# A change to a kernel

A Trainium2 kernel in raw Bass. Each change is traced through the code before it is run; then its result is given, and at the end why.

## The inputs

From the reference program:

~~~python
D_MODEL = 1024
BATCH = 1
SEQ = 512
DEPTH = 1
D_MIX = D_MODEL
HEAD_DIM = 64
ATTN_WIDTH = D_MIX // 2
CONV_WIDTH = D_MIX - ATTN_WIDTH
N_HEADS = ATTN_WIDTH // HEAD_DIM
N_KV_HEADS = 2
GQA_GROUP = N_HEADS // N_KV_HEADS
KV_WIDTH = N_KV_HEADS * HEAD_DIM
N_CONV_GROUPS = CONV_WIDTH // HEAD_DIM
WINDOW = 128
CONV_K = 3
IN_WIDTH = ATTN_WIDTH + 2 * KV_WIDTH + 3 * CONV_WIDTH
N_KEYS = 128
N_EXPERTS = N_KEYS * N_KEYS
PEER_HEADS = 8
PEER_TOPK = 16
D_KEY = 256
D_HALF = D_KEY // 2
PEER_CHUNK = 128
EPS = 1e-6
NEG = -1e30
DEPTH_2 = 2
N_MIXERS = 2
MLA_HEADS = 8
MLA_Q_LORA = 256
MLA_KV_LORA = 256
MLA_NOPE = 128
MLA_ROPE = 64
MLA_V = 128
ROPE_THETA = 10000.0
Q_BLOCK = 128
HGRN_HEADS = 8
HGRN_DK = D_MODEL // HGRN_HEADS
HGRN_DV = D_MODEL // HGRN_HEADS
HGRN_CHUNK = 64
D_FF = ((8 * D_MODEL // 3 + 255) // 256) * 256
D_PLE = 256
LN_EPS = 1e-5
RMS_EPS = 1e-6
DEEPNORM_ALPHA = (2 * DEPTH_2) ** 0.25
DEEPNORM_BETA = (8 * DEPTH_2) ** -0.25
_drawn_inputs = setup_inputs
def setup_inputs(seed=0):
    out = dict(first_inputs(seed))
    for name, value in second_inputs(seed + 1).items():
        if name != "x":
            out[name + "_2"] = value
    return out
def setup_inputs(seed=0):
    import zlib
    import numpy as np
    out = dict(_drawn_inputs(seed))
    spreads = {}
    factors = {'norm1_g': 3.454,
     'b_in': 3.007,
     'attn_sinks': 8.0,
     'attn_out_g': 5.021,
     'conv_out_g': 5.349,
     'b_out': 4.044,
     'norm2_g': 4.016,
     'final_g': 3.237,
     'mla_q_norm_2': 8.0,
     'mla_kv_norm_2': 8.0,
     'hgrn_lb_logits_2': 8.0,
     'hgrn_out_norm_2': 5.839}
    for name, (base, spread) in spreads.items():
        noise = np.random.default_rng([zlib.crc32(name.encode()), seed]).standard_normal(out[name].shape)
        drawn = base * np.exp(spread * noise) if base else spread * noise
        out[name] = __import__('jax').numpy.asarray(drawn.astype(out[name].dtype))
    for name, factor in factors.items():
        out[name] = (out[name] * factor).astype(out[name].dtype)
    return out
~~~

## The kernel

This version passes the check below. Parts that the changes do not touch are left out, as marked.

~~~python
import numpy as np
import concourse.bass as bass
from concourse import mybir
from contextlib import ExitStack
F32 = mybir.dt.float32
F32R = mybir.dt.float32r
U32 = mybir.dt.uint32
I32 = mybir.dt.int32
ALU = mybir.AluOpType
ACT = mybir.ActivationFunctionType
AX = mybir.AxisListType.X
PLANES = 74
P = 128
T = 512
D = 1024
KC = D // P
TB = T // P
RING = 4
SPLIT = 2
BLOCKS = 8
HEADS = 8
HD = 64
NKEY = 128
# ... lines 24 to 28 left out
FF = 22
# ... lines 30 to 32 left out
CH = 64
NCH = T // CH
LEVELS = 6
PARTS = [("w_in", 18), ("w_v", 1), ("w_out", 8), ("w_query", 16), ("keys", 2), ("up", NKEY), ("down", NKEY)]
# ... lines 37 to 43 stand in the diff
for _name, _n in PARTS:
    FIRST[_name] = NTILES
# ... lines 46 to 52 stand in the diff
for _name, _n in PRODUCTS:
# ... lines 54 to 65 stand in the diff
for _name, _n in NORMS:
    NSQ[_name] = _s0
    _s0 += _n
# ... lines 69 to 71 left out
SPL = {}
_n0 = 0
for _name, _n in SPLITS:
    SPL[_name] = _n0
    _n0 += _n
# ... lines 77 to 83 stand in the diff
        ("kv_norm", 2), ("lb", 16), ("out_norm", 8), ("ln_mix_g", 16), ("ln_mix_b", 16), ("ln_ffn_g", 16),
        ("ln_ffn_b", 16), ("inv_freq", 1), ("sin_sign", 1)]
COL = {}
_c = 0
for _name, _n in COLS:
# ... lines 89 to 93 left out
def build(nc, stream, ada_w, x_in, params, positions, ple_in, out, gate_map, gelu_map):
    with ExitStack() as ctx:
        def sb(name, shape, dt=F32):
            return ctx.enter_context(nc.sbuf_tensor(name, shape, dt))
        def sem(name):
            return ctx.enter_context(nc.semaphore(name))
        ps = ctx.enter_context(nc.psum_tensor("ps", [P, 8, T], F32))
        ring = [sb(f"ring{i}", [P, BLOCKS, P]) for i in range(RING)]
        whi = [sb(f"whi{i}", [P, BLOCKS, P], F32R) for i in range(SPLIT)]
        wlo = [sb(f"wlo{i}", [P, BLOCKS, P], F32R) for i in range(SPLIT)]
# ... lines 104 to 108 left out
        parts = {name: [overlay(f"{name}_{side}", first, n, F32R) for side, first in zip(("hi", "lo"), PARTS_AT[name])]
# ... lines 110 to 112 left out
        gated = overlay("gated", HFF, 2, F32)
        A = sb("A", [P, PLANES, T])
        par = sb("par", [P, NCOLS])
# ... lines 116 to 122 stand in the diff
        win_mask = sb("win_mask", [P, 2 * P])
        diag_mask = sb("diag_mask", [P, P])
        level_mask = sb("level_mask", [P, LEVELS, P])
        scan_keep = sb("scan_keep", [P, T])
        small = sb("small", [P, 96])
        eps = sb("eps", [P, 2])
        early_root = sb("early_root", [P, len(NORMS)])
        dec = sb("dec", [P, HEADS, NCH])
        weights_loaded = [sem(f"weights_loaded{i}") for i in range(RING)]
# ... lines 132 to 137 left out
        hi_ready = sem("hi_ready")
        lo_ready = sem("lo_ready")
        tiles_started = sem("tiles_started")
        product_ready = sem("product_ready")
        bank_free = sem("bank_free")
# ... lines 143 to 158 left out
        scaled_ready = sem("scaled_ready")
# ... lines 160 to 197 left out
        forget_in = sem("forget_in")
        log_ready = sem("log_ready")
        cum_ready = sem("cum_ready")
        decay_in = sem("decay_in")
        decay_ready = sem("decay_ready")
# ... lines 203 to 208 stand in the diff
        pair_ready = sem("pair_ready")
# ... lines 210 to 218 stand in the diff
        block = ctx.enter_context(nc.Block())
        def col(name, j=0, n=1):
            return par[:, COL[name] + j:COL[name] + j + n]
        def plane(i):
            return A[:, i, :]
        class Steps:
            def __init__(self, eng, s):
                self.eng, self.sem, self.n = eng, s, 0
            def do(self, ins):
                ins.then_inc(self.sem, 1)
                self.n += 1
                return self.n
            def wait(self, n=None):
                self.eng.wait_ge(self.sem, self.n if n is None else n)
        SHIFT1, SCALE1, GATE1, SHIFT2, SCALE2, GATE2 = range(0, 48, 8)
        def ada_col(part, j=0, n=1):
            return ada[:, part + j:part + j + n]
        ADA_FIRST, ADA_RING, ADA_ROWS = 24, 0, (56, 58)
# ... lines 237 to 243 left out
        GS1, LB, OMLB = 0, 8, 16
# ... lines 245 to 258 left out
        hot2, hot1 = (hots[:, a, :].rearrange("p (s i) -> p s i", s=4) for a in range(2))
        routed = accf[:, 1664:2048].rearrange("p (a t) -> p a t", a=3)
# ... lines 261 to 276 stand in the diff
        def sm(unit, c, n=1):
            return small[:, 64 + 16 * (unit % 2) + c:64 + 16 * (unit % 2) + c + n]
# ... lines 279 to 285 stand in the diff
        @block.tensor
        def _(pe):
            mm = nc.tensor.matmul
            def tile_in(tile, i=0):
                pe.wait_ge(split_ready, i + tile + 1)
                return whi[tile % SPLIT], wlo[tile % SPLIT]
            def three(out_, left, right, start, stop):
                (lh, ll), (rh, rl) = left, right
                first = mm(out_, lh, rh, start=start, stop=False)
                mm(out_, lh, rl, start=False, stop=False)
                return first, mm(out_, ll, rh, start=False, stop=stop)
            def by_token(tiles, operand, kb, p0):
                pe.wait_ge(bank_free, 2 + p0)
                for k in range(kb):
                    wh, wl = tile_in(FIRST[tiles] + k)
# ... lines 301 to 310 left out
            def linear(name, operand, kb=8, tiles=None, first=0, count=None, mean_of=None):
# ... lines 312 to 333 left out
                loops = n // per
                if mean_of:
                    def mean(j, i=0):
                        pe.wait_ge(residual_ready, i * per + RES[mean_of] + j + 1)
# ... lines 338 to 343 left out
                    with pe.Fori(2, loops) as i:
                        some(t0, p0, i, per)
                        mean(-2, i)
                        mean(-1, i)
# ... lines 348 to 356 stand in the diff
                else:
                    some(t0, p0, 0, n, EASED)
            def sums(name):
# ... lines 360 to 363 left out
                for j in range(k):
                    c = NSQ[name] + j
                    pe.wait_ge(sq_ready, c + 1)
                    out_, left = ps[:, 2 + g % 2, :], ones[:]
                    if name in PACKED:
                        out_, left = ps[0:32, 2 + g % 2, :], PACKED[name][:, 28 - 4 * j:60 - 4 * j]
                    mm(out_, left, plane(NORM[name][0] + c % 4), start=j == 0, stop=j == k - 1).then_inc(sq_used, 1)
            def spread(name):
                pe.wait_ge(rstd_ready, NUMBER[name] + 1)
# ... lines 373 to 382 stand in the diff
                tiles, loaded, value = ada_group(g)
                pe.wait_ge(loaded, value)
# ... lines 385 to 391 left out
            def ada_columns(part):
                pe.wait_ge(row_ready, part + 1)
                if part:
                    pe.wait_ge(ada_ready, part)
# ... lines 396 to 599 left out
            def ffn_and_ple(i):
                linear(f"ffn_in{i}", f"mix{i}")
                linear(f"ffn_down{i}", f"ff{i}", kb=FF, mean_of=f"ffn{i}")
                sums(f"ffn{i}")
# ... lines 604 to 672 stand in the diff
        @block.scalar
        def _(act):
            fn = nc.scalar.activation
            def take(name, j, out_, func=ACT.Copy, **kw):
                p = PROD[name] + j
                act.wait_ge(product_ready, p + 1)
                fn(out_, ps[:, p % 2, :], func, **kw).then_inc(bank_free, 1)
            def norm(name, src, ready, width, eps):
# ... lines 681 to 693 left out
            def high(name, src, ready, func=ACT.Copy, **kw):
                for j in range(dict(SPLITS)[name]):
                    ready(j)
                    fn(hi(name, j), src(j), func, **{k: x(j) for k, x in kw.items()}).then_inc(hi_ready, 1)
# ... lines 698 to 889 left out
            def take_values(name, at, first):
                for j in range(2 * TB):
                    act.wait_ge(product_ready, PROD[name] + at + j + 1)
                    fn(A[:, first + 4 * (j % 2):first + 4 * (j % 2) + 4, j // 2 * P:j // 2 * P + P],
                       ps[:, j, :].rearrange("p (h e) -> p h e", h=4), ACT.Copy).then_inc(bank_free, 1)
# ... lines 895 to 927 left out
            def ffn_and_ple(f):
# ... lines 929 to 931 left out
                with act.Fori(0, FF // 2) as i:
                    for j in range(2):
                        p = PROD[f"ffn_in{f}"] + 2 * j
                        act.wait_ge(product_ready, i * 4 + p + 1)
                        fn(plane(SG + j), ps[:, p % 2, :], ACT.Silu).then_inc(bank_free, 1)
                        act.wait_ge(product_ready, i * 4 + p + 2)
                        fn(plane(UU + j), ps[:, (p + 1) % 2, :], ACT.Copy).then_inc(bank_free, 1)
                        act.wait_ge(ff_ready, i * 2 + FF * f + j + 1)
                        fn(parts[f"ff{f}"][0][:, bass.ds(i * 2 + j, 1), :], gated[:, j:j + 1, :], ACT.Copy)\
                            .then_inc(hi_ready, 1)
# ... lines 942 to 944 left out
                high(f"p{f}", lambda j: plane(PRAW + j), lambda j: act.wait_ge(p_loaded, 16 * (f + 1)))
                for j in range(KC):
                    take(f"ple_gate{f}", j, plane(TMPG + j), ACT.Sigmoid)
                for j in range(KC):
# ... lines 949 to 989 stand in the diff
        @block.vector
        def _(dve):
            v = nc.vector
            own = Steps(dve, dve_step)
            def taken(name, j):
                dve.wait_ge(bank_free, 2 + PROD[name] + j + 1)
            def inverse(name):
                dve.wait_ge(root_ready, NUMBER[name] + 1)
                r = A[0:32 if name in PACKED else P, NORM[name][1], :]
                v.reciprocal(r, r).then_inc(rstd_ready, 1)
            def scaled(name, j, src, gain, dst):
                if name in PACKED:
                    rstd = ps[:, 4 + j % 2, :]
                    dve.wait_ge(spread_ready, KC * list(PACKED).index(name) + j + 1)
                else:
                    rstd = plane(NORM[name][1])
                    dve.wait_ge(rstd_ready, NUMBER[name] + 1)
                v.scalar_tensor_tensor(out=dst, in0=src, scalar=gain, in1=rstd, op0=ALU.mult, op1=ALU.mult)\
                    .then_inc(scaled_ready, 1)
            def low(name, j, src, shift=None):
                dve.wait_ge(hi_ready, SPL[name] + j + 1)
                h = hi(name, j).bitcast(F32)
                if shift is None:
                    ins = v.tensor_tensor(lo(name, j), src, h, ALU.subtract)
                else:
                    ins = v.scalar_tensor_tensor(out=lo(name, j), in0=src, scalar=shift, in1=h, op0=ALU.add,
                                                 op1=ALU.subtract)
                ins.then_inc(lo_ready, 1)
            def behind(n, step, then):
                for j in range(n + 1):
                    if j < n:
                        step(j)
                    if j:
                        then(j - 1)
# ... lines 1024 to 1368 left out
            def ffn_and_ple(f):
                layer_norm(f"mix{f}", "ln_mix_g", "ln_mix_b")
                ff_hi, ff_lo = parts[f"ff{f}"]
                with dve.Fori(0, FF // 2) as i:
                    for j in range(2):
# ... lines 1374 to 1376 left out
                        v.tensor_tensor(ff_lo[:, bass.ds(i * 2 + j, 1), :], gated[:, j:j + 1, :],
                                        ff_hi[:, bass.ds(i * 2 + j, 1), :].bitcast(F32), ALU.subtract)\
                            .then_inc(lo_ready, 1)
# ... lines 1380 to 1385 left out
                def add_ple(j):
                    taken(f"ple_proj{f}", j)
                    own.do(v.tensor_tensor(plane(TMPP + j), plane(TMPP + j), plane(TMPG + j), ALU.mult))
                    own.wait()
                    v.tensor_tensor(X[:, j, :], X[:, j, :], plane(TMPP + j), ALU.add).then_inc(residual_ready, 1)
# ... lines 1391 to 1474 stand in the diff
        def _(pool):
            g = nc.gpsimd
            own = Steps(pool, pool_step)
            def select(ap, op, fill, base, pattern, mult):
# ... lines 1479 to 1485 stand in the diff
            own.do(g.memset(diag_mask[:], 0.0))
            own.do(g.memset(level_mask[:], 0.0))
            own.do(g.memset(scan_keep[:], 1.0))
# ... lines 1489 to 1496 stand in the diff
            own.wait()
            select(ident[:], ALU.not_equal, 1.0, 0, [[-1, P]], 1)
# ... lines 1499 to 1511 left out
            def split(slot, n, i=0):
                raw, h, rest = ring[slot], whi[slot % SPLIT], wlo[slot % SPLIT]
                pool.wait_ge(weights_loaded[slot], i * 16 + 16 * (n // RING + 1))
                if n >= SPLIT:
                    pool.wait_ge(tiles_started, i * RING + n - SPLIT + 2)
                pool.sem_inc(split_begun, 1)
                g.tensor_scalar(h[:], raw[:], 1.0, 0.0, ALU.mult, ALU.add).then_inc(whi_ready, 1)
                pool.wait_ge(whi_ready, i * RING + n + 1)
                g.tensor_tensor(rest[:], raw[:], h[:].bitcast(F32), ALU.subtract).then_inc(split_ready, 1)
            def split_tiles(n0, n1):
                loops = (n1 - n0) // RING
                with pool.Fori(0, loops) as i:
                    for n in range(n0, n0 + RING):
                        split(n % RING, n, i)
                for n in range(n0 + loops * RING, n1):
# ... lines 1527 to 1547 stand in the diff
            def load_ada(g):
                tiles, loaded, _ = ada_group(g)
                sp.dma_start(tiles, ada_w[4 * g:4 * g + 4].rearrange("k p n -> p k n")).then_inc(loaded, 16)
# ... lines 1551 to 1556 left out
            def refill(n, i=0):
                sp.wait_ge(split_ready, i * RING + n - RING + 1)
                sp.dma_start(ring[n % RING][:], stream[bass.ds(i * RING + n, 1)].rearrange("a p b n -> (a p) b n"))\
                    .then_inc(weights_loaded[n % RING], 16)
            def refills(n0, n1):
                loops = (n1 - n0) // RING
# ... lines 1563 to 1582 left out
def blocks(w):
    w = np.asarray(w)
    k, n = w.shape
    return w.reshape(k // P, P, n // P, P).transpose(0, 2, 1, 3)
def by_output(w, pad=0):
    b = blocks(w).transpose(1, 0, 2, 3)
    if pad:
        b = np.concatenate([b, np.zeros((b.shape[0], pad, P, P), b.dtype)], axis=1)
    return b.reshape(-1, P, P)
def columns(v, n=None):
    return np.asarray(v).reshape(-1, P).T
def kernel(**inputs):
# ... lines 1595 to 1597 left out
    parts = {}
# ... lines 1599 to 1619 left out
    for i in range(2):
        w = a["ffn_w_in_2"][i].reshape(D, 2, FF, P).transpose(0, 2, 1, 3).reshape(D, -1)
        parts[f"ffn_in{i}"] = by_output(w)
        parts[f"ffn_down{i}"] = by_output(a["ffn_w_down_2"][i], pad=24 - FF)
# ... lines 1624 to 1632 stand in the diff
    freq = (10000.0 ** (-np.arange(0, 64, 2, dtype=np.float32) / np.float32(64))).astype(np.float32)
    sign = np.repeat([-1.0, 1.0], 32)
    cols = dict(
# ... lines 1636 to 1640 left out
        out_norm=columns(a["hgrn_out_norm_2"]), ln_mix_g=columns(a["ln_mix_g_2"]), ln_mix_b=columns(a["ln_mix_b_2"]),
# ... lines 1642 to 1661 left out
~~~

## The check

Each version is built for the chip and then run in the instruction-level simulator with its race detector on. The run must end, and the outputs must be finite and agree with the reference within bounds. A version can fail by a data race, a semaphore race, a deadlock, NaN or inf, wrong values, a read of memory that it has not written, or a refusal by the build. The simulator fills memory that was never written with NaN and refuses most reads of bytes that still belong to an earlier tile. The race detector takes semaphore waits and drains, with what follows from them, as order. Queue order serves between TensorE's matmuls and transposes, except in the row-tile case below; on another engine it does not order a compute instruction's write after an earlier compute instruction's read, whatever the distance. It also counts as data races, when nothing orders them, two engines on one PSUM bank and 32-partition quadrant, reads included; two matmuls from different row tiles of one tiling mode into one bank and quadrant; and two Pool instructions in which different Q7 cores both read or both write the same 16 partitions, the cores being counted from each operand's start partition. A wait on an engine's compute instruction covers its earlier compute instructions. Most reads of SBUF or PSUM bytes last written under another tensor's name are refused, padding included.

## Change 1, to the kernel above

~~~diff
--- before.py
+++ after.py
@@ -37,7 +37,7 @@
 PARTS += [("dqkv", 6), ("uq", 4), ("uv", 2), ("uk", 2), ("w_o", 8)]
 for _i in range(2):
     if _i:
-        PARTS += [("hgrn_in", 16), ("hgrn_v", 8), ("hgrn_gate", 8), ("hgrn_o", 8)]
+        PARTS += [("hgrn", 32), ("hgrn_o", 8)]
     PARTS += [(f"ffn_in{_i}", 2 * FF), (f"ffn_down{_i}", 24), (f"ple_gate{_i}", 8), (f"ple_proj{_i}", 2)]
 FIRST = {}
 NTILES = 0
@@ -46,7 +46,7 @@
     NTILES += _n
 PRODUCTS = [("w_in", 19), ("w_out", 8), ("w_query", 16), ("keys", 16), ("up", NKEY)]
 PRODUCTS += [("dqkv", 6), ("uq", 16), ("uv", 8), ("uk", 8), ("w_o", 8), ("ffn_in0", 2 * FF), ("ffn_down0", 8),
-             ("ple_gate0", 8), ("ple_proj0", 8), ("hgrn_in", 32), ("hgrn_o", 8), ("ffn_in1", 2 * FF),
+             ("ple_gate0", 8), ("ple_proj0", 8), ("hgrn", 32), ("hgrn_o", 8), ("ffn_in1", 2 * FF),
              ("ffn_down1", 8), ("ple_gate1", 8), ("ple_proj1", 8)]
 PROD = {}
 _p = 0
@@ -54,12 +54,11 @@
     PROD[_name] = _p
     _p += _n
 NORMS = [("norm1", KC), ("heads", KC), ("norm2", KC), ("final", KC), ("cq", 2), ("ckv", 2), ("mix0", KC), ("ffn0", KC),
-         ("hgrn", HEADS), ("mix1", KC), ("ffn1", KC)]
+         ("mix1", KC), ("ffn1", KC)]
 SUMMED = dict(NORMS)
 EASED = {}
-for _name, _at in (("uv", 0), ("hgrn_in", 16)):
-    for _q in range(2):
-        EASED[PROD[_name] + _at + 8 + _q] = 2 + PROD[_name] + _at + (PROD[_name] + _at + _q) % 2 + 1
+for _q in range(2):
+    EASED[PROD["uv"] + 8 + _q] = 2 + PROD["uv"] + (PROD["uv"] + _q) % 2 + 1
 NUMBER = {_name: _i for _i, (_name, _) in enumerate(NORMS)}
 NSQ = {}
 _s0 = 0
@@ -77,7 +76,7 @@
 PARTS_AT = dict(mixed=(32, 36), norm1=(0, 8), mix=(0, 8), norm2=(0, 8), x_mla=(0, 8),
                 cq=(32, 36), ckv=(34, 38),
                 o_mla=(24, 32), mix0=(0, 8), ff0=(22, 44), ffn0=(22, 30), p0=(58, 60), x_hgrn=(0, 8),
-                o_hgrn=(24, 32), mix1=(0, 8), ff1=(22, 44), ffn1=(22, 30), p1=(58, 60))
+                o_hgrn=(56, 64), mix1=(0, 8), ff1=(22, 44), ffn1=(22, 30), p1=(58, 60))
 HFF = 20
 COLS = [("c", 8), ("b_ada", 48), ("norm1_g", 8), ("b_in", 18), ("b_v", 1), ("sinks", 8), ("conv_w", 12),
         ("attn_out_g", 4), ("conv_out_g", 4), ("b_out", 8), ("norm2_g", 8), ("final_g", 8), ("q_norm", 2),
@@ -116,7 +115,6 @@
         ada = sb("ada", [P, 48])
         cs = sb("cs", [P, 8])
         ones = sb("ones", [P, P])
-        pick_plane = sb("pick_plane", [P, 60])
         pick_halves = sb("pick_halves", [P, 60])
         ident = sb("ident", [P, P])
         iota = sb("iota", [P, P])
@@ -203,6 +201,12 @@
         khat_ready = sem("khat_ready")
         kt_ready = sem("kt_ready")
         kt_taken = sem("kt_taken")
+        vt_ready = sem("vt_ready")
+        vt_taken = sem("vt_taken")
+        hsq_ready = sem("hsq_ready")
+        hsum_ready = sem("hsum_ready")
+        hroot_ready = sem("hroot_ready")
+        hrstd_ready = sem("hrstd_ready")
         gap_ready = sem("gap_ready")
         gap_exp = sem("gap_exp")
         level_ready = sem("level_ready")
@@ -210,9 +214,7 @@
         masked_ready = sem("masked_ready")
         intra_ready = sem("intra_ready")
         intra_taken = sem("intra_taken")
-        inter_ready = sem("inter_ready")
         delta_ready = sem("delta_ready")
-        inter_added = sem("inter_added")
         state_ready = sem("state_ready")
         gated_ready = sem("gated_ready")
         stored = sem("stored")
@@ -261,16 +263,22 @@
         DOWN, COS, SIN, ANG, POS, CQN, CKN, QN, QR, QS, KN, VM, OM = 16, 64, 65, 66, 71, 27, 29, 40, 48, 52, 56, 0, 8
         MPROBS, MPT = (64, 66), (68, 70)
         TMPO, CENTER, SG, UU, TMPD, TMPG, TMPP, PRAW = 40, 56, 16, 18, 0, 40, 48, 66
-        HQ, HLF, HK, HV, HGT, HG, HKH, HKT, HO, HM, HE, HMASK = 16, 24, 32, 40, 48, 56, 64, 8, 64, 72, 0, 4
-        STATES = [A[:, first:first + 2, :].rearrange("p a t -> p (a t)").rearrange("p (h e) -> p h e", h=HEADS)
-                  for first in (6, 4)]
+        HQ, HLF, HK, HVF, HG, HKH, HKT, HV, HGT, HE, HM, HMASK = 16, 18, 20, 22, 24, 26, 27, 28, 30, 32, 44, 46
+        HSTATE, HO, HSQ, HRS = 48, 52, 54, 55
+        FORGET, VALUE, OUT_GATE, QUERY = range(4)
+        SLOTS = 8
+        def two(first, h):
+            return plane(first + h % 2)
+        def states(h, c):
+            first = HSTATE + 2 * (h % 2) + c // 4
+            return A[:, first, c % 4 * P:c % 4 * P + P]
         def hi(name, j):
             return parts[name][0][:, j, :]
         def lo(name, j):
             return parts[name][1][:, j, :]
         NORM = {}
         NORM.update(norm1=(68, 72), heads=(68, 16), norm2=(68, 72), final=(68, 72),
-                    cq=(68, 72), ckv=(68, 73), mix0=(68, 72), ffn0=(68, 72), hgrn=(0, 16), mix1=(68, 72),
+                    cq=(68, 72), ckv=(68, 73), mix0=(68, 72), ffn0=(68, 72), mix1=(68, 72),
                     ffn1=(68, 72))
         AFTER = {"mix0": "mla", "ffn0": "ffn0", "mix1": "hgrn", "ffn1": "ffn1"}
         eps_col = {1e-6: eps[:, 0:1], 1e-5: eps[:, 1:2]}
@@ -279,7 +287,7 @@
         LN = {"mix0": 0, "ffn0": 1, "mix1": 2, "ffn1": 3}
         spread_halves = A[0:32, PQ:PQ + 2, :].rearrange("p a (j m) -> p (a j) m", m=P)
         SCALED = NSQ
-        PACKED = {"heads": pick_halves, "hgrn": pick_plane}
+        PACKED = {"heads": pick_halves}
         RES = {"w_out": 0, "peer": 8, "mla": 16, "ffn0": 24, "ple0": 32, "hgrn": 40, "ffn1": 48, "ple1": 56}
         WIN_ORDER = (0, 2, 1, 3)
         UNITS = 8
@@ -348,9 +356,7 @@
                     mean(KC - 2)
                     mean(KC - 1).then_inc(mean_ready, 1)
                 elif loops > 1:
-                    if p0 in EASED:
-                        some(t0, p0, 0, per, EASED)
-                    with pe.Fori(int(p0 in EASED), loops) as i:
+                    with pe.Fori(0, loops) as i:
                         some(t0, p0, i, per)
                     if n > loops * per:
                         some(t0 + loops * body, p0 + loops * per, 0, n - loops * per)
@@ -373,10 +379,7 @@
                 for j in range(SUMMED[name]):
                     if j >= 2:
                         pe.wait_ge(scaled_ready, SCALED[name] + j - 1)
-                    left = spread_halves[:, j, :]
-                    if name == "hgrn":
-                        left = ident[0:32, 4 * j:4 * j + 1].broadcast_to([32, P])
-                    mm(ps[:, 4 + j % 2, :], left, A[0:32, NORM[name][1], :], start=True, stop=True)\
+                    mm(ps[:, 4 + j % 2, :], spread_halves[:, j, :], A[0:32, NORM[name][1], :], start=True, stop=True)\
                         .then_inc(spread_ready, 1)
             def ada_sum(g):
                 part = g // 2
@@ -604,69 +607,93 @@
                 linear(f"ple_gate{i}", f"ffn{i}")
                 linear(f"ple_proj{i}", f"p{i}", kb=2)
             ffn_and_ple(0)
-            linear("hgrn_in", "x_hgrn", count=16)
-            by_token("hgrn_v", "x_hgrn", KC, PROD["hgrn_in"] + 16)
-            linear("hgrn_in", "x_hgrn", tiles="hgrn_gate", first=24, count=8)
-            for h in range(HEADS):
-                pe.wait_ge(khat_ready, h + 1)
-                if h >= 2:
-                    pe.wait_ge(kt_taken, h - 1)
+            def hgrn_linear(h, s):
+                part, half = divmod(s, 2)
+                t, p = FIRST["hgrn"] + 4 * h + part, PROD["hgrn"] + 4 * h + part
+                for k in range(4 * half, 4 * half + 4):
+                    if k == 0:
+                        tile_in(t)
+                        pe.wait_ge(bank_free, p + 1)
+                    if h == 0 and part == 0:
+                        pe.wait_ge(lo_ready, SPL["x_hgrn"] + k + 1)
+                    wh, wl = (x[t % SPLIT][:, k, :] for x in (whi, wlo))
+                    begun, last = three(ps[:, p % 2, :], (wh, wl), (hi("x_hgrn", k), lo("x_hgrn", k)), k == 0,
+                                        k == KC - 1)
+                    if k == 0:
+                        begun.then_inc(tiles_started, 1)
+                    if k == KC - 1:
+                        last.then_inc(product_ready, 1)
+            def hgrn_turn(bank, src):
                 for tb in range(TB):
-                    last = nc.tensor.transpose(ps[:, 2 + h % 2, tb * P:(tb + 1) * P], A[:, HKH + h, tb * P:(tb + 1) * P],
-                                               ident[:])
-                last.then_inc(kt_ready, 1)
-            def pairs(u):
-                h, lv = divmod(u, LEVELS + 1)
+                    r = slice(tb * P, (tb + 1) * P)
+                    last = nc.tensor.transpose(ps[:, bank, r], src[:, r], ident[:])
+                return last
+            def hgrn_pairs(h, lv):
+                u = h * (LEVELS + 1) + lv
                 if lv < LEVELS:
                     pe.wait_ge(level_ready, h * LEVELS + lv + 1)
                     k_ap = q_ap = plane(HM + (h * LEVELS + lv) % 2)
                 else:
-                    k_ap, q_ap = plane(HK + h), plane(HQ + h)
+                    k_ap, q_ap = two(HK, h), two(HQ, h)
                 if u >= 2:
                     pe.wait_ge(masked_ready, u - 1)
                 for tb in range(TB):
                     r = slice(tb * P, (tb + 1) * P)
                     last = mm(ps[:, 6 + u % 2, r], k_ap[:, r], q_ap[:, r], start=True, stop=True)
                 last.then_inc(pair_ready, 1)
-            n_units = HEADS * (LEVELS + 1)
-            pe.wait_ge(kt_taken, HEADS)
-            pairs(0)
-            for u in range(n_units):
-                h, lv = divmod(u, LEVELS + 1)
-                if u + 1 < n_units:
-                    pairs(u + 1)
-                pe.wait_ge(masked_ready, u + 1)
-                if lv == 0 and h >= 2:
-                    pe.wait_ge(intra_taken, h - 1)
+            def hgrn_delta(h, c0, c1, bank):
+                if h:
+                    pe.wait_ge(state_ready, (NCH - 1) * h)
+                for c in range(c0, c1):
+                    r = slice(64 * (c % 2), 64 * (c % 2) + 64)
+                    w = slice((c // 2) * P, (c // 2) * P + P)
+                    last = mm(ps[:, bank, (c - c0) * P:(c - c0) * P + P], A[r, HKT, w], A[r, HV + h % 2, w],
+                              start=True, stop=True)
+                last.then_inc(delta_ready, 1)
+            def hgrn_out(h):
+                pe.wait_ge(masked_ready, (LEVELS + 1) * (h + 1))
+                if h:
+                    pe.wait_ge(intra_taken, h)
                 for tb in range(TB):
                     r = slice(tb * P, (tb + 1) * P)
-                    last = mm(ps[:, 4 + h % 2, r], A[:, HV + h, r], A[:, HMASK + u % 2, r], start=lv == 0 and tb == 0,
-                              stop=lv == LEVELS, skip_group_check=True)
+                    mm(ps[:, 4, r], two(HV, h)[:, r], two(HMASK, h)[:, r], start=tb == 0, stop=False,
+                       skip_group_check=True)
+                for c in range(1, NCH):
+                    pe.wait_ge(state_ready, (NCH - 1) * h + c)
+                    r = slice(c * CH, (c + 1) * CH)
+                    last = mm(ps[:, 4, r], states(h, c - 1), two(HLF, h)[:, r], start=False, stop=c == NCH - 1,
+                              skip_group_check=True)
                 last.then_inc(intra_ready, 1)
-            def chunk_delta(c):
-                if c >= 2:
-                    pe.wait_ge(state_ready, HEADS * (c - 1))
-                r = slice(64 * (c % 2), 64 * (c % 2) + 64)
-                w = slice((c // 2) * P, (c // 2) * P + P)
-                for h in range(HEADS):
-                    last = mm(ps[:, 2 + 2 * (c % 2) + h // 4, (h % 4) * P:(h % 4) * P + P], A[r, HKT + h, w],
-                              A[r, HV + h, w], start=True, stop=True)
-                last.then_inc(delta_ready, 1)
-            pe.wait_ge(intra_taken, HEADS)
-            chunk_delta(0)
-            chunk_delta(1)
-            for c in range(1, NCH):
-                if c >= 3:
-                    pe.wait_ge(inter_added, c - 2)
-                pe.wait_ge(state_ready, HEADS * c)
-                for h in range(HEADS):
-                    last = mm(ps[:, 6 + c % 2, h * CH:(h + 1) * CH], STATES[(c - 1) % 2][:, h, :],
-                              A[:, HLF + h, c * CH:(c + 1) * CH], start=True, stop=True)
-                last.then_inc(inter_ready, 1)
-                if c + 1 < NCH - 1:
-                    chunk_delta(c + 1)
-            sums("hgrn")
-            spread("hgrn")
+            for i in range(HEADS + 2):
+                a, b, c = i, i - 1, i - 2
+                for s in range(SLOTS):
+                    if a < HEADS:
+                        hgrn_linear(a, s)
+                    if c >= 0:
+                        if s == 0:
+                            hgrn_out(c)
+                        if s == 2:
+                            pe.wait_ge(hsq_ready, c + 1)
+                            if b < HEADS:
+                                pe.wait_ge(vt_taken, b + 1)
+                            mm(ps[:, 2, :], ones[:], plane(HSQ), start=True, stop=True).then_inc(hsum_ready, 1)
+                    if 0 <= b < HEADS:
+                        if s == 0:
+                            pe.wait_ge(khat_ready, b + 1)
+                            if b >= 2:
+                                pe.wait_ge(hroot_ready, b - 1)
+                            hgrn_turn(2, plane(HKH)).then_inc(kt_ready, 1)
+                        if s == 1:
+                            pe.wait_ge(bank_free, 2 + PROD["hgrn"] + 4 * b + VALUE + 1)
+                            pe.wait_ge(kt_taken, b + 1)
+                            hgrn_turn(2, plane(HVF)).then_inc(vt_ready, 1)
+                        if s == 2:
+                            pe.wait_ge(vt_taken, b + 1)
+                            hgrn_delta(b, 0, 4, 3)
+                        if s == 3:
+                            hgrn_delta(b, 4, 7, 5)
+                        if s >= 1:
+                            hgrn_pairs(b, s - 1)
             linear("hgrn_o", "o_hgrn", mean_of="hgrn")
             sums("mix1")
             ffn_and_ple(1)
@@ -949,41 +976,68 @@
                     take(f"ple_proj{f}", j, plane(TMPP + j))
             ffn_and_ple(0)
             high("x_hgrn", lambda j: X[:, j, :], lambda j: act.wait_ge(residual_ready, RES["ple0"] + j + 1))
-            for j in range(8):
-                take("hgrn_in", j, plane(HQ + j), ACT.Silu)
-            for j in range(8):
-                p = PROD["hgrn_in"] + 8 + j
-                act.wait_ge(product_ready, p + 1)
-                fn(plane(HLF + j), ps[:, p % 2, :], ACT.Sigmoid)
-                fn(plane(HK + j), ps[:, p % 2, :], ACT.Sigmoid, scale=-1.0).then_inc(bank_free, 1)
-            for h in range(HEADS):
-                act.wait_ge(forget_in, h + 1)
-                fn(plane(HLF + h), plane(HLF + h), ACT.Ln).then_inc(log_ready, 1)
-            for h in range(HEADS):
-                act.wait_ge(cum_ready, h + 1)
-                fn(plane(HLF + h), plane(HG + h), ACT.Exp).then_inc(decay_ready, 1)
-                act.wait_ge(decay_in, h + 1)
-                fn(plane(HKH + h), plane(HKH + h), ACT.Exp).then_inc(decay_ready, 1)
-            ends = A[:, HG:HG + 8, :].rearrange("p h (c t) -> p h c t", c=NCH)[:, :, :, CH - 1]
-            fn(dec[:], ends, ACT.Exp).then_inc(decay_ready, 1)
-            take_values("hgrn_in", 16, HV)
-            for j in range(8):
-                take("hgrn_in", 24 + j, plane(HGT + j), ACT.Silu)
-            for h in range(HEADS):
-                act.wait_ge(kt_ready, h + 1)
-                fn(plane(HKT + h), ps[:, 2 + h % 2, :], ACT.Copy).then_inc(kt_taken, 1)
-            for h in range(HEADS):
-                for lv in range(LEVELS):
-                    e = h * LEVELS + lv
-                    act.wait_ge(gap_ready, e + 1)
-                    fn(plane(HE + e % 4), plane(HE + e % 4), ACT.Exp).then_inc(gap_exp, 1)
-                if h:
-                    act.wait_ge(intra_ready, (LEVELS + 1) * h)
-                    fn(plane(HO + h - 1), ps[:, 4 + (h - 1) % 2, :], ACT.Copy).then_inc(intra_taken, 1)
-            act.wait_ge(intra_ready, (LEVELS + 1) * HEADS)
-            fn(plane(HO + HEADS - 1), ps[:, 4 + (HEADS - 1) % 2, :], ACT.Copy).then_inc(intra_taken, 1)
-            norm("hgrn", lambda j: plane(HO + j), lambda j: act.wait_ge(inter_added, NCH - 1), P, 1e-6)
-            high("o_hgrn", lambda j: plane(HO + j), lambda j: act.wait_ge(gated_ready, j + 1))
+            for i in range(HEADS + 3):
+                a, b, c, d = i, i - 1, i - 2, i - 3
+                if 0 <= b < HEADS:
+                    if b >= 2:
+                        act.wait_ge(pair_ready, (LEVELS + 1) * (b - 1))
+                    take("hgrn", 4 * b + QUERY, two(HQ, b), ACT.Silu)
+                    act.wait_ge(kt_ready, b + 1)
+                    if b:
+                        act.wait_ge(delta_ready, 2 * b)
+                    fn(plane(HKT), ps[:, 2, :], ACT.Copy).then_inc(kt_taken, 1)
+                if 0 <= c < HEADS:
+                    act.wait_ge(intra_ready, c + 1)
+                    if c >= 2:
+                        act.wait_ge(lo_ready, SPL["o_hgrn"] + c - 1)
+                    fn(two(HO, c), ps[:, 4, :], ACT.Copy)
+                    if c:
+                        act.wait_ge(hsum_ready, c)
+                    fn(plane(HSQ), ps[:, 4, :], ACT.Square).then_inc(hsq_ready, 1)
+                    act.sem_inc(intra_taken, 1)
+                if 0 <= b < HEADS:
+                    act.wait_ge(vt_ready, b + 1)
+                    if b >= 2:
+                        act.wait_ge(intra_ready, b - 1)
+                    fn(two(HV, b), ps[:, 2, :], ACT.Copy).then_inc(vt_taken, 1)
+                if 0 <= d < HEADS:
+                    act.wait_ge(gated_ready, d + 1)
+                    fn(hi("o_hgrn", d), two(HO, d), ACT.Copy).then_inc(hi_ready, 1)
+                if a < HEADS:
+                    p = PROD["hgrn"] + 4 * a + FORGET
+                    act.wait_ge(product_ready, p + 1)
+                    if a >= 2:
+                        act.wait_ge(intra_ready, a - 1)
+                        act.wait_ge(pair_ready, (LEVELS + 1) * (a - 1))
+                    fn(two(HLF, a), ps[:, p % 2, :], ACT.Sigmoid)
+                    fn(two(HK, a), ps[:, p % 2, :], ACT.Sigmoid, scale=-1.0).then_inc(bank_free, 1)
+                if 0 <= c < HEADS:
+                    act.wait_ge(hsum_ready, c + 1)
+                    if c:
+                        act.wait_ge(gated_ready, c)
+                    fn(plane(HRS), ps[:, 2, :], ACT.Sqrt, scale=1.0 / P, bias=eps_col[1e-6]).then_inc(hroot_ready, 1)
+                if a < HEADS:
+                    act.wait_ge(forget_in, a + 1)
+                    fn(two(HLF, a), two(HLF, a), ACT.Ln).then_inc(log_ready, 1)
+                    if a:
+                        act.wait_ge(vt_ready, a)
+                    take("hgrn", 4 * a + VALUE, plane(HVF))
+                    act.wait_ge(cum_ready, a + 1)
+                    fn(two(HLF, a), two(HG, a), ACT.Exp).then_inc(decay_ready, 1)
+                    act.wait_ge(decay_in, a + 1)
+                    fn(plane(HKH), plane(HKH), ACT.Exp).then_inc(decay_ready, 1)
+                    ends = two(HG, a).rearrange("p (c t) -> p c t", c=NCH)[:, :, CH - 1]
+                    if a:
+                        act.wait_ge(state_ready, (NCH - 1) * a)
+                    fn(dec[:, a, :], ends, ACT.Exp).then_inc(decay_ready, 1)
+                    for lv in range(LEVELS):
+                        e = a * LEVELS + lv
+                        act.wait_ge(gap_ready, e + 1)
+                        x = plane(HE + e % (2 * LEVELS))
+                        fn(x, x, ACT.Exp).then_inc(gap_exp, 1)
+                    if a >= 2:
+                        act.wait_ge(gated_ready, a - 1)
+                    take("hgrn", 4 * a + OUT_GATE, two(HGT, a), ACT.Silu)
             for j in range(KC):
                 take("hgrn_o", j, plane(TMPO + j))
             ffn_and_ple(1)
@@ -1391,84 +1445,124 @@
                 behind(KC, add_ple, lambda j: low("x_hgrn", j, X[:, j, :]) if f == 0 else None)
             residual("w_o", TMPO)
             ffn_and_ple(0)
-            for h in range(HEADS):
-                taken("hgrn_in", 8 + h)
-                lf = plane(HLF + h)
+            def by_level(ap, lv):
+                return ap.rearrange("p (b two m) -> p b two m", two=2, m=2 ** lv)
+            def by_block(ap):
+                return ap.rearrange("p (b t) -> p b t", b=TB)
+            def forget(h):
+                taken("hgrn", 4 * h + FORGET)
+                lf, k = two(HLF, h), two(HK, h)
                 own.do(v.tensor_scalar(lf, lf, small[:, OMLB + h:OMLB + h + 1], small[:, LB + h:LB + h + 1], ALU.mult,
                                        ALU.add))
-                own.do(v.tensor_scalar(plane(HK + h), plane(HK + h), small[:, OMLB + h:OMLB + h + 1], None, ALU.mult))
+                own.do(v.tensor_scalar(k, k, small[:, OMLB + h:OMLB + h + 1], None, ALU.mult))
                 own.wait()
                 v.tensor_scalar(lf, lf, 2.0 ** -63, None, ALU.max).then_inc(forget_in, 1)
-            for h in range(HEADS):
+            def cumulate(h):
                 dve.wait_ge(log_ready, h + 1)
-                v.tensor_tensor_scan(plane(HG + h), scan_keep[:], plane(HLF + h), 0.0, ALU.mult, ALU.add)\
+                if h >= 2:
+                    dve.wait_ge(gap_ready, LEVELS * (h - 1))
+                v.tensor_tensor_scan(two(HG, h), scan_keep[:], two(HLF, h), 0.0, ALU.mult, ALU.add)\
                     .then_inc(cum_ready, 1)
+            def to_end(h):
                 dve.wait_ge(cum_ready, h + 1)
-                g4 = plane(HG + h).rearrange("p (c t) -> p c t", c=NCH)
-                v.tensor_tensor(plane(HKH + h).rearrange("p (c t) -> p c t", c=NCH),
-                                g4[:, :, CH - 1:CH].broadcast_to([P, NCH, CH]), g4, ALU.subtract)\
-                    .then_inc(decay_in, 1)
-            for h in range(HEADS):
-                dve.wait_ge(decay_ready, 2 * h + 2)
-                own.do(v.tensor_tensor(plane(HLF + h), plane(HLF + h), plane(HQ + h), ALU.mult))
-                v.tensor_tensor(plane(HKH + h), plane(HKH + h), plane(HK + h), ALU.mult).then_inc(khat_ready, 1)
-            def by_level(ap, lv):
-                return ap.rearrange("p (b two m) -> p b two m", two=2, m=2 ** lv)
-            def make_level(e):
-                h, lv = divmod(e, LEVELS)
+                if h:
+                    dve.wait_ge(kt_ready, h)
+                g4 = two(HG, h).rearrange("p (c t) -> p c t", c=NCH)
+                v.tensor_tensor(plane(HKH).rearrange("p (c t) -> p c t", c=NCH),
+                                g4[:, :, CH - 1:CH].broadcast_to([P, NCH, CH]), g4, ALU.subtract).then_inc(decay_in, 1)
+            def decayed_key(h):
+                dve.wait_ge(decay_ready, 3 * h + 2)
+                v.tensor_tensor(plane(HKH), plane(HKH), two(HK, h), ALU.mult).then_inc(khat_ready, 1)
+            def decayed_query(h):
+                own.do(v.tensor_tensor(two(HLF, h), two(HLF, h), two(HQ, h), ALU.mult))
+            def make_level(h, lv):
+                e = h * LEVELS + lv
+                if lv == 0:
+                    taken("hgrn", 4 * h + QUERY)
                 dve.wait_ge(gap_exp, e + 1)
                 if e >= 2:
-                    last_unit = ((e - 2) // LEVELS) * (LEVELS + 1) + (e - 2) % LEVELS
-                    dve.wait_ge(pair_ready, last_unit + 1)
-                m, x = by_level(plane(HM + e % 2), lv), by_level(plane(HE + e % 4), lv)
-                v.tensor_tensor(m[:, :, 1, :], x[:, :, 1, :], by_level(plane(HQ + h), lv)[:, :, 1, :], ALU.mult)
-                v.tensor_tensor(m[:, :, 0, :], x[:, :, 0, :], by_level(plane(HK + h), lv)[:, :, 0, :], ALU.mult)\
+                    dve.wait_ge(pair_ready, (e - 2) // LEVELS * (LEVELS + 1) + (e - 2) % LEVELS + 1)
+                m, x = by_level(plane(HM + e % 2), lv), by_level(plane(HE + e % (2 * LEVELS)), lv)
+                v.tensor_tensor(m[:, :, 1, :], x[:, :, 1, :], by_level(two(HQ, h), lv)[:, :, 1, :], ALU.mult)
+                v.tensor_tensor(m[:, :, 0, :], x[:, :, 0, :], by_level(two(HK, h), lv)[:, :, 0, :], ALU.mult)\
                     .then_inc(level_ready, 1)
-            def mask_pairs(u):
-                h, lv = divmod(u, LEVELS + 1)
+            def keep_pairs(h, lv):
+                u = h * (LEVELS + 1) + lv
                 mask = level_mask[:, lv, :] if lv < LEVELS else ident[:]
                 dve.wait_ge(pair_ready, u + 1)
-                if u >= 2:
-                    dve.wait_ge(intra_ready, u - 1)
-                v.tensor_tensor(plane(HMASK + u % 2).rearrange("p (b t) -> p b t", b=TB),
-                                ps[:, 6 + u % 2, :].rearrange("p (b t) -> p b t", b=TB),
-                                mask.unsqueeze(1).broadcast_to([P, TB, P]), ALU.mult).then_inc(masked_ready, 1)
-            make_level(0)
-            for u in range(HEADS * (LEVELS + 1)):
-                h, lv = divmod(u, LEVELS + 1)
-                if lv != LEVELS - 1 and h * LEVELS + lv + (lv < LEVELS) < HEADS * LEVELS:
-                    make_level(h * LEVELS + lv + (lv < LEVELS))
-                mask_pairs(u)
-            ov = A[:, HO:HO + 8, :]
-            def update_state(c):
-                dve.wait_ge(delta_ready, c + 1)
-                if c:
-                    dve.wait_ge(state_ready, HEADS * c)
-                if c >= 2:
-                    dve.wait_ge(inter_ready, c - 1)
-                for h in range(HEADS):
-                    d = ps[:, 2 + 2 * (c % 2) + h // 4, (h % 4) * P:(h % 4) * P + P]
-                    new = STATES[c % 2][:, h, :]
+                pairs, kept = by_block(ps[:, 6 + u % 2, :]), by_block(two(HMASK, h))
+                if lv == 0:
+                    if h >= 2:
+                        dve.wait_ge(intra_ready, h - 1)
+                    ins = v.tensor_tensor(kept, pairs, mask.unsqueeze(1).broadcast_to([P, TB, P]), ALU.mult)
+                else:
+                    dve.wait_ge(masked_ready, u)
+                    ins = v.copy_predicated(kept, mask.bitcast(U32).unsqueeze(1).broadcast_to([P, TB, P]), pairs)
+                ins.then_inc(masked_ready, 1)
+            def update_states(h, c0, c1, bank):
+                dve.wait_ge(delta_ready, 2 * h + (1 if c0 == 0 else 2))
+                dve.wait_ge(decay_ready, 3 * h + 3)
+                if c0 == 0 and h >= 2:
+                    dve.wait_ge(intra_ready, h - 1)
+                for c in range(c0, c1):
+                    d = ps[:, bank, (c - c0) * P:(c - c0) * P + P]
                     if c == 0:
-                        v.tensor_copy(new, d).then_inc(state_ready, 1)
+                        v.tensor_copy(states(h, 0), d).then_inc(state_ready, 1)
                     else:
-                        v.scalar_tensor_tensor(out=new, in0=STATES[(c - 1) % 2][:, h, :], scalar=dec[:, h, c:c + 1],
-                                               in1=d, op0=ALU.mult, op1=ALU.add).then_inc(state_ready, 1)
-            update_state(0)
-            for c in range(1, NCH):
-                if c < NCH - 1:
-                    update_state(c)
-                dve.wait_ge(inter_ready, c)
-                o_c = ov[:, :, c * CH:(c + 1) * CH]
-                v.tensor_tensor(o_c, o_c, ps[:, 6 + c % 2, :].rearrange("p (h t) -> p h t", h=HEADS), ALU.add)\
-                    .then_inc(inter_added, 1)
-            inverse("hgrn")
-            dve.wait_ge(inter_added, NCH - 1)
+                        dve.wait_ge(state_ready, (NCH - 1) * h + c)
+                        v.scalar_tensor_tensor(out=states(h, c), in0=states(h, c - 1), scalar=dec[:, h, c:c + 1], in1=d,
+                                               op0=ALU.mult, op1=ALU.add).then_inc(state_ready, 1)
+            def invert_root(h):
+                dve.wait_ge(hroot_ready, h + 1)
+                v.reciprocal(plane(HRS), plane(HRS)).then_inc(hrstd_ready, 1)
+            def normed(h):
+                dve.wait_ge(hrstd_ready, h + 1)
+                own.do(v.scalar_tensor_tensor(out=two(HO, h), in0=two(HO, h), scalar=col("out_norm", h), in1=plane(HRS),
+                                              op0=ALU.mult, op1=ALU.mult))
             def gate_output(h):
-                scaled("hgrn", h, plane(HO + h), col("out_norm", h), plane(HO + h))
-                dve.wait_ge(scaled_ready, SCALED["hgrn"] + h + 1)
-                v.tensor_tensor(plane(HO + h), plane(HO + h), plane(HGT + h), ALU.mult).then_inc(gated_ready, 1)
-            behind(HEADS, gate_output, lambda h: low("o_hgrn", h, plane(HO + h)))
+                taken("hgrn", 4 * h + OUT_GATE)
+                own.wait()
+                v.tensor_tensor(two(HO, h), two(HO, h), two(HGT, h), ALU.mult).then_inc(gated_ready, 1)
+            for i in range(HEADS + 3):
+                a, b, c, d = i, i - 1, i - 2, i - 3
+                if 0 <= d < HEADS:
+                    gate_output(d)
+                if 0 <= b < HEADS:
+                    make_level(b, 0)
+                    make_level(b, 1)
+                    decayed_query(b)
+                if 0 <= d < HEADS:
+                    low("o_hgrn", d, two(HO, d))
+                if 0 <= b < HEADS:
+                    keep_pairs(b, 0)
+                    make_level(b, 2)
+                    keep_pairs(b, 1)
+                    make_level(b, 3)
+                if a < HEADS:
+                    forget(a)
+                if 0 <= b < HEADS:
+                    keep_pairs(b, 2)
+                    make_level(b, 4)
+                    update_states(b, 0, 4, 3)
+                    keep_pairs(b, 3)
+                    make_level(b, 5)
+                if a < HEADS:
+                    cumulate(a)
+                if 0 <= b < HEADS:
+                    keep_pairs(b, 4)
+                    update_states(b, 4, 7, 5)
+                if a < HEADS:
+                    to_end(a)
+                if 0 <= b < HEADS:
+                    keep_pairs(b, 5)
+                if 0 <= c < HEADS:
+                    invert_root(c)
+                if 0 <= b < HEADS:
+                    keep_pairs(b, 6)
+                if 0 <= c < HEADS:
+                    normed(c)
+                if a < HEADS:
+                    decayed_key(a)
             residual("hgrn_o", TMPO)
             ffn_and_ple(1)
         @block.gpsimd
@@ -1479,7 +1573,6 @@
                 own.wait()
                 own.do(g.affine_select(out=ap, in_=ap, compare_op=op, fill=fill, base=base, pattern=pattern,
                                        channel_multiplier=mult))
-            own.do(g.memset(pick_plane[:], 0.0))
             own.do(g.memset(pick_halves[:], 0.0))
             own.do(g.memset(ident[:], 0.0))
             own.do(g.memset(win_mask[:], 0.0))
@@ -1489,8 +1582,6 @@
             own.wait()
             own.do(g.memset(scan_keep[:].rearrange("p (c t) -> p c t", c=NCH)[:, :, 0:1], 0.0))
             own.do(g.iota(iota[:], [[1, P]], base=0, channel_multiplier=0, allow_small_or_imprecise_dtypes=True))
-            own.do(g.memset(pick_plane[:, 28:32], 1.0))
-            own.wait()
             own.do(g.memset(pick_halves[0:64, 28:30], 1.0))
             own.wait()
             own.do(g.memset(pick_halves[64:P, 30:32], 1.0))
@@ -1527,21 +1618,29 @@
                     split(n % RING, n)
             for n in range(RING):
                 split(n, n)
-            split_tiles(RING, FIRST["hgrn_o"])
-            pool.wait_ge(decay_ready, 2 * HEADS)
-            pool.wait_ge(kt_taken, HEADS)
+            split_tiles(RING, FIRST["hgrn"] + 2)
+            def gaps(h, lv):
+                e = h * LEVELS + lv
+                m = 2 ** lv
+                gv = two(HG, h).rearrange("p (b two m) -> p b two m", two=2, m=m)
+                xv = plane(HE + e % (2 * LEVELS)).rearrange("p (b two m) -> p b two m", two=2, m=m)
+                mid = gv[:, :, 0, m - 1:m].broadcast_to([P, T // (2 * m), m])
+                g.tensor_tensor(xv[:, :, 1, :], gv[:, :, 1, :], mid, ALU.subtract)
+                g.tensor_tensor(xv[:, :, 0, :], mid, gv[:, :, 0, :], ALU.subtract).then_inc(gap_ready, 1)
             for h in range(HEADS):
-                for lv in range(LEVELS):
-                    e = h * LEVELS + lv
-                    if e >= 4:
-                        pool.wait_ge(level_ready, e - 3)
-                    m = 2 ** lv
-                    gv = plane(HG + h).rearrange("p (b two m) -> p b two m", two=2, m=m)
-                    xv = plane(HE + e % 4).rearrange("p (b two m) -> p b two m", two=2, m=m)
-                    mid = gv[:, :, 0, m - 1:m].broadcast_to([P, T // (2 * m), m])
-                    g.tensor_tensor(xv[:, :, 1, :], gv[:, :, 1, :], mid, ALU.subtract)
-                    g.tensor_tensor(xv[:, :, 0, :], mid, gv[:, :, 0, :], ALU.subtract).then_inc(gap_ready, 1)
-            split_tiles(FIRST["hgrn_o"], NTILES)
+                n = FIRST["hgrn"] + 4 * h + 2
+                split(n % RING, n)
+                split((n + 1) % RING, n + 1)
+                pool.wait_ge(cum_ready, h + 1)
+                if h >= 2:
+                    pool.wait_ge(level_ready, LEVELS * (h - 1))
+                for lv in range(3):
+                    gaps(h, lv)
+                split((n + 2) % RING, n + 2)
+                for lv in range(3, LEVELS):
+                    gaps(h, lv)
+                split((n + 3) % RING, n + 3)
+            split_tiles(FIRST["hgrn_o"] + 2, NTILES)
         @block.sync
         def _(sp):
             sp.dma_start(par[:], params).then_inc(params_loaded, 16)
@@ -1624,9 +1723,7 @@
         parts[f"ple_gate{i}"] = by_output(a["ple_w_gate_2"][i])
         parts[f"ple_proj{i}"] = by_output(a["ple_w_proj_2"][i])
     w = a["hgrn_w_in_2"][0]
-    parts["hgrn_in"] = by_output(w[:, 0:2048])
-    parts["hgrn_v"] = blocks(w[:, 2048:3072]).reshape(-1, P, P)
-    parts["hgrn_gate"] = by_output(w[:, 3072:4096])
+    parts["hgrn"] = by_output(w.reshape(D, 4, HEADS, P)[:, (1, 2, 3, 0)].transpose(0, 2, 1, 3).reshape(D, -1))
     parts["hgrn_o"] = by_output(a["hgrn_w_o_2"][0])
     flat = np.concatenate([parts[name] for name, n in PARTS if n])
     stream = np.ascontiguousarray(flat.reshape(NTILES, BLOCKS, P, P).transpose(0, 2, 1, 3))
~~~

### Trace

1. The diff, in its order:
   - PARTS and PRODUCTS merge the HGRN projections into `("hgrn", 32)`. Both totals stay at 32.
   - NORMS, EASED, PACKED, NORM and `spread` lose their "hgrn" branches, and `pick_plane` goes.
   - `o_hgrn` moves to planes 56..63 (hi) and 64..71 (lo).
   - Six semaphores arrive (`vt_*`, `hsq_ready`, `hsum_ready`, `hroot_ready`, `hrstd_ready`); `inter_ready` and `inter_added` go.
   - New planes: HQ 16, HLF 18, HK 20, HVF 22, HG 24, HKH 26, HKT 27, HV 28, HGT 30, HE 32..43, HM 44, HMASK 46, HSTATE 48..51, HO 52, HSQ 54, HRS 55.
   - TensorE becomes a pipeline over heads: banks 0/1 for products, 2 for turns and sums, 3 and 5 for deltas, 4 for output, 6/7 for pairs.
   - ScalarE, VectorE and Pool get matching loops. The host reorders the weight columns.

2. Weights. The old columns are query, forget, value and gate. `[:, (1, 2, 3, 0)].transpose(0, 2, 1, 3)` gives, per head, forget, value, gate, query, which matches `FORGET, VALUE, OUT_GATE, QUERY = range(4)`. `by_output` yields 32 tiles of 8 blocks, and `wh[:, k, :]` reads block k. The layout agrees.

3. Product banks. `pe.wait_ge(bank_free, p + 1)` must cover the release of product p-2. `taken` waits for `2 + PROD + j + 1`, so product p-2 is released at 2+(p-2)+1 = p+1. ScalarE releases FORGET, VALUE and OUT_GATE in trip a and QUERY first in trip a+1, which is product order. This closes.

4. Does Pool's split order lock up? `split(n)` waits for `tiles_started` n, which means tile n-1 has begun. Let F be `FIRST["hgrn"]`. For head 0, F+2 needs VALUE begun. F+3 needs OUT_GATE begun, which needs FORGET taken; ScalarE takes it first. `gaps(0..2)` then need `cum_ready` 1, which needs FORGET and Ln only. F+4 needs QUERY begun, hence VALUE taken, and that take precedes the `cum_ready` wait. F+5 needs FORGET of head 1 begun, hence OUT_GATE of head 0 taken, which follows `gap_exp` of level 5; Pool issues that gap before `split(F+5)`. No cycle.

5. A middle trip, i=2 (a=2, b=1, c=0).
   - TensorE: `hgrn_out(0)` needs `masked_ready` 7, given at the end of VectorE's trip 1. The K turn needs `khat_ready` 2, from the same trip.
   - ScalarE: QUERY(1), `kt_ready` 2, `delta_ready` 2 (head 0's second delta, trip 1 s=3), `intra_ready` 1, then `vt_ready` 2.
   - TensorE at s=2 needs `hsq_ready` 1 and `vt_taken` 2, both issued by ScalarE before its `hsum_ready` wait.
   - VectorE's `forget(2)` follows `keep_pairs(1,1)`, whose pair is issued at s=2. TensorE first needs FORGET(2) released at s=4.
   
   The trip runs through. In the last trips only c and d remain: `hgrn_out(7)` in trip 9, and `gate_output(7)` in trip 10 after `normed(7)`. No circular wait appears.

6. Bank 4. `act.sem_inc(intra_taken, 1)` is a sequencer increment. The Trainium skill's PSUM page says such an increment can fire while the engine instruction is still in flight, so by itself it does not protect the reads of bank 4. Can `hgrn_out(1)` overwrite bank 4 under the Square? TensorE in trip 2, s=2 executed `pe.wait_ge(hsq_ready, c + 1)` with value 1. That increment is attached to the Square, and a wait on it covers the earlier HO copy. `hgrn_out(1)` is in trip 3. That wait closes it.

7. Bank 2. The K turn of b waits for `hroot_ready` b-1, the Sqrt of head b-2. The V turn waits for `kt_taken`, and the sum for `vt_taken`. Each reader is finished before the next writer. Closed.

8. Banks 6/7. Pair u waits for `masked_ready` u-1, so the reader of pair u-2 is done. `copy_predicated` reads one PSUM tensor, with mask and output in SBUF; `wait_ge(masked_ready, u)` orders it behind the previous write of HMASK. Level 0 writes the whole plane first, so nothing unwritten is kept. Closed.

9. Bank 3 in `hgrn_delta`:
   `r = slice(64 * (c % 2), 64 * (c % 2) + 64)` and
   `mm(ps[:, bank, (c - c0) * P:(c - c0) * P + P], A[r, HKT, w], A[r, HV + h % 2, w], start=True, stop=True)`.
   Trip i=1, s=2 calls `hgrn_delta(0, 0, 4, 3)`:
   - c=0: partitions 0..63, bank 3, columns 0..127.
   - c=1: partitions 64..127, bank 3, columns 128..255.
   - c=2: partitions 0..63, columns 256..383.
   - c=3: partitions 64..127, columns 384..511.
   
   The operands contract over 64 rows, so the array row tile follows their start partition: row tile 0 for even c, row tile 64 for odd c. All four outputs cover partitions 0..127, hence all four quadrants of bank 3.

10. Does anything order c=0 and c=1? Between them there is no `wait_ge`; the loop body only computes slices and issues `mm`. The single `then_inc(delta_ready, 1)` hangs on the last one. Queue order is therefore the only candidate, and the check excludes it across row tiles. The Trainium skill's PSUM page states that different row tiles may not access one bank at the same time, that software must keep them apart, and that measured cases raised a collision. Disjoint columns do not help, since the collision is by bank and quadrant.

11. Was this already so before? The removed `chunk_delta` wrote bank `2 + 2 * (c % 2) + h // 4`: even chunks in banks 2/3, odd chunks in 4/5. Each bank saw one row tile per chunk, and a bank returned only to the same row tile two chunks later. The new bank choice drops the `c % 2` term, so the separation is lost. The suspicion stands.

12. The second half, `hgrn_delta(h, 4, 7, 5)`, repeats it in bank 5: c=4 on row tile 0, c=5 on 64, c=6 on 0. Across heads, c=3 of head h and c=0 of head h+1 in bank 3 are ordered by `pe.wait_ge(state_ready, (NCH - 1) * h)`, as VectorE has by then read those outputs. The fault lies within one call.

13. Remaining places.
    - State count: `update_states` increments 4+3 = 7 per head, matching `(NCH - 1) * h`.
    - HKT: rewritten after `delta_ready` 2b.
    - HKH: rewritten after `kt_ready` h.
    - HE: twelve planes, reused two heads later after `level_ready` 6(h-1).
    - `o_hgrn` lo covers planes 66 and 67, which are also PRAW; the DMA filling PRAW is left out, so nothing is concluded there.

14. Weighing. The semaphore counts traced agree, no cycle was found, and the weight order is right. The one fault found is on every schedule: alternating row tiles into bank 3, first at trip 1 of the head pipeline, with no wait between. The PRAW question is later and unproven. The forecast is a data race of the PSUM bank kind, reported on the delta matmuls.

Verdict before the run: it fails with a data race (chance of passing: 5 in 100).

### Result

The version failed with a data race.

~~~text
PsumBankConflict: PSUM bank conflict (core 0): PE WRITE(ps) and the earlier PE WRITE(ps) both use PSUM bank 3, partitions 0-31, and nothing orders them: the earlier instruction is PE instruction #10853 and engine PE is only synchronized with PE instructions through #10836. PSUM collision: two Tensor Engine matmuls from different row tiles (stationary operands at SBUF partitions 0 and 64, tiling mode 64x128) write the same PSUM bank quadrant (partitions 0-127 and 0-127) without ordering. The PE array runs different row tiles of one tiling mode concurrently; on trn2 this is NRT error 1004 (PSUM_COLLISION) at 4 or more fp32 columns per matmul and silently wrong sums at 1-2 columns.
Prior Instruction I-4095 :  PE Matmult wait:S[vt_taken]>=1 out=[dt.float32@ps_set+1536:[[4096, 128], [1, 128]]] in=[dt.float32@A_set+14336:[[37888, 64], [1, 128]], dt.float32@A_set+13824:[[37888, 64], [1, 128]]] start_tensor_calc=True stop_tensor_calc=True tile_size=(64, 128) tile_position=(0, 0) 
Current Instruction I-4096 :  PE Matmult out=[dt.float32@ps_set+1664:[[4096, 128], [1, 128]]] in=[dt.float32@A_set+2439168:[[37888, 64], [1, 128]], dt.float32@A_set+2438656:[[37888, 64], [1, 128]]] start_tensor_calc=True stop_tensor_calc=True tile_size=(64, 128) tile_position=(64, 0) 
~~~

## Trying a fix

Steps 9 to 12 found this. The two writes, at columns 0 and 128 of bank 3, are c=0 (tile_position (0, 0)) and c=1 ((64, 0)) of `hgrn_delta`; #10853 is unsynchronized beyond #10836. Each bank must serve one row tile; bank 5 has the same slip.

~~~diff
--- before.py
+++ after.py
@@ -642,5 +642,5 @@
                     last = mm(ps[:, 6 + u % 2, r], k_ap[:, r], q_ap[:, r], start=True, stop=True)
                 last.then_inc(pair_ready, 1)
-            def hgrn_delta(h, c0, c1, bank):
+            def hgrn_delta(h, c0, c1):
                 if h:
                     pe.wait_ge(state_ready, (NCH - 1) * h)
@@ -648,5 +648,5 @@
                     r = slice(64 * (c % 2), 64 * (c % 2) + 64)
                     w = slice((c // 2) * P, (c // 2) * P + P)
-                    last = mm(ps[:, bank, (c - c0) * P:(c - c0) * P + P], A[r, HKT, w], A[r, HV + h % 2, w],
+                    last = mm(ps[:, 3 + 2 * (c % 2), w], A[r, HKT, w], A[r, HV + h % 2, w],
                               start=True, stop=True)
                 last.then_inc(delta_ready, 1)
@@ -690,7 +690,7 @@
                         if s == 2:
                             pe.wait_ge(vt_taken, b + 1)
-                            hgrn_delta(b, 0, 4, 3)
+                            hgrn_delta(b, 0, 4)
                         if s == 3:
-                            hgrn_delta(b, 4, 7, 5)
+                            hgrn_delta(b, 4, 7)
                         if s >= 1:
                             hgrn_pairs(b, s - 1)
@@ -1500,11 +1500,11 @@
                     ins = v.copy_predicated(kept, mask.bitcast(U32).unsqueeze(1).broadcast_to([P, TB, P]), pairs)
                 ins.then_inc(masked_ready, 1)
-            def update_states(h, c0, c1, bank):
-                dve.wait_ge(delta_ready, 2 * h + (1 if c0 == 0 else 2))
+            def update_states(h, c0, c1):
+                dve.wait_ge(delta_ready, 2 * h + 2)
                 dve.wait_ge(decay_ready, 3 * h + 3)
                 if c0 == 0 and h >= 2:
                     dve.wait_ge(intra_ready, h - 1)
                 for c in range(c0, c1):
-                    d = ps[:, bank, (c - c0) * P:(c - c0) * P + P]
+                    d = ps[:, 3 + 2 * (c % 2), c // 2 * P:c // 2 * P + P]
                     if c == 0:
                         v.tensor_copy(states(h, 0), d).then_inc(state_ready, 1)
@@ -1544,5 +1544,5 @@
                     keep_pairs(b, 2)
                     make_level(b, 4)
-                    update_states(b, 0, 4, 3)
+                    update_states(b, 0, 4)
                     keep_pairs(b, 3)
                     make_level(b, 5)
@@ -1551,5 +1551,5 @@
                 if 0 <= b < HEADS:
                     keep_pairs(b, 4)
-                    update_states(b, 4, 7, 5)
+                    update_states(b, 4, 7)
                 if a < HEADS:
                     to_end(a)
~~~

Even chunks fill bank 3's four column blocks, odd chunks three of bank 5, so each bank sees one row tile. VectorE now waits for both delta calls before reading either bank; `keep_pairs(b, 2)` already needs a pair issued after the second call, so no cycle arises. The next head waits for all seven states. Hidden faults remain possible, chiefly the left-out DMA into PRAW beside `o_hgrn` lo. Chance of passing: 80 in 100.

The patched version passed the check.

The run confirms that one row tile per bank clears the race and that the trips still end; the patched version was not run on a chip. The patch cures the fault. The hunks were not tested apart. The wait `2 * h + 2` adds no order on VectorE, since `keep_pairs(b, 2)` already waits for a later TensorE instruction. The sentence "Each bank must serve one row tile" is stricter than the rule: a wait for the earlier matmul before the one from the other row tile would also order them. The cause's "#10853 is unsynchronized beyond #10836" is inexact: PE is synchronized "with PE instructions through #10836". PRAW's left-out load showed no fault.

## Why change 1 failed

The deciding rule is in the message and on the Trainium skill's PSUM page: different row tiles may not access one bank at the same time, and software must keep them apart. Before the change, the term `2 * (c % 2)` in the bank number gave each parity of chunk its own banks.

A chip would be harmed: each output is 128 fp32 columns, and the page measured error 1004 at four or more. This kernel on a chip: not run.

The trace in hindsight. The forecast was right. Steps 9 and 10 decided it, and both hold. Step 11 correctly finds the old protection.

Step 12's repeat in bank 5 is not in the message, which reports only the first pair; the patched version does not have it.

Step 13 left the PRAW overlap open because the load is left out. The patch does not touch those planes and the patched version passes, so the check finds no fault there. The patched version also runs to its end, which bears out step 4, whose waits the patch leaves alone. It bears out step 5 as well: both delta calls stay at s=2 and s=3, and the stronger wait in `update_states` asks only for what `keep_pairs(b, 2)` had already waited for.

To carry over. When matmuls that contract over fewer than 128 rows at different start partitions are regrouped, list for each PSUM bank and 32-partition quadrant the row tiles that write it; two different ones of one tiling mode with nothing but queue order between them race, even on disjoint columns.
